# Two-layer encoder and two-layer decoder transformer over 256 tokens

A Trainium2 kernel in raw Bass, and a series of changes to it. Each change is traced through the code, then its result is given.

The kernel keeps the residual `h` in SBUF and runs two encoder layers (ffn, mix, cross, ffn), a final norm and two hybrid decoder layers, with the encoder and the decoder each a loop on every compute engine. SP streams weight slabs into a ring of five, PE projects into eight PSUM banks, ACT evaluates table functions and copies, DVE does elementwise work and residual adds, and GpSimd prepares mask and start tiles. Each `Worker` counts its own `tell` increments per named semaphore, and `wait(sig, k)` waits for the count at the start of the scope plus k, with loop trips added from the loop register. Every block starts with a norm: ACT squares `h`, PE sums over features, ACT forms the reciprocal root with Ln and Exp, and DVE scales. Every block ends in `add_residual`, which reads four PSUM banks, adds them to four pairs of `h` slices and tells "h" four times.

## The inputs

The reference program's inputs, by name, type and shape:

~~~text
x: float32 [1, 256, 1024]
mem: float32 [1, 256, 1024]
ffn1_norm: float32 [2, 1024]
ffn1_w_in: float32 [2, 1024, 5632]
ffn1_w_out: float32 [2, 2816, 1024]
mix_norm: float32 [2, 1024]
w_in: float32 [2, 1024, 3592]
conv_w: float32 [2, 4, 1536]
a_log: float32 [2, 4]
dt_bias: float32 [2, 4]
sb_out_norm: float32 [2, 512]
gdn_out_norm: float32 [2, 128]
w_out: float32 [2, 1024, 1024]
xattn_norm: float32 [2, 1024]
mem_norm: float32 [2, 1024]
xattn_w_q: float32 [2, 1024, 1024]
xattn_w_kv: float32 [2, 1024, 2048]
xattn_w_o: float32 [2, 1024, 1024]
ffn2_norm: float32 [2, 1024]
ffn2_w_in: float32 [2, 1024, 5632]
ffn2_w_out: float32 [2, 2816, 1024]
final_norm: float32 [1024]
norm_g_2: float32 [2, 1024]
w_in_2: float32 [2, 1024, 7058]
b_f_2: float32 [2, 6]
b_gate_2: float32 [2, 3072]
moba_qk_g_2: float32 [2, 2, 64]
nsa_q_g_2: float32 [2, 64]
nsa_k_g_2: float32 [2, 3, 64]
fox_qk_g_2: float32 [2, 2, 64]
cmp_pe_2: float32 [2, 2, 32, 64]
cmp_w1_2: float32 [2, 2, 2048, 256]
cmp_w2_2: float32 [2, 2, 256, 64]
w_up_moba_2: float32 [2, 384, 1024]
w_up_nsa_2: float32 [2, 256, 1024]
w_up_fox_2: float32 [2, 384, 1024]
w_out_2: float32 [2, 1024, 1024]
~~~

## The kernel

This version passes the check below. Parts that the changes do not touch are left out, as marked.

~~~python
from contextlib import ExitStack, contextmanager
import numpy as np
import concourse.bass as bass
from concourse import mybir
F32 = mybir.dt.float32
F32R = mybir.dt.float32r
ALU = mybir.AluOpType
AF = mybir.ActivationFunctionType
AX = mybir.AxisListType.X
P = 128
T = 256
D = 1024
KD = D // P
LAYERS = 2
FF = 2816
KF = FF // P
EPS = 1e-6
BLOCKS = 16
SLAB = BLOCKS * P
RING = 5
ENC_SLABS, DEC_SLABS = 100, 40
ENC_ROUNDS, DEC_ROUNDS = ENC_SLABS // RING, DEC_SLABS // RING
SLABS = LAYERS * (ENC_SLABS + DEC_SLABS)
SB_HEADS, GH = 8, 4
XH = 4
LEVELS = 7
NH = 4
NCMP = (T - 32) // 16 + 1
TRI = 3 * P
BIG = 1e30
HEAD_LEN, BODY = 7, 5
BODIES = (KF - HEAD_LEN) // BODY
HALF = BLOCKS // 2
HALVES, AHEAD = 5, 3
FFN_SLABS = 3 * KF * KD // BLOCKS
assert BODY == RING and 2 * BODY % HALVES == 0 and HALF == KD and RING == HALVES
PAIRS, ROPED = 8, 5
# ... lines 38 to 44 left out
    def __call__(self, table, name):
        a, b = self.at[name]
        return table[:, a:b]
CONST = Columns(ones=P, eps=1, pad=7, ident=P, bones=P, le=P, ge=P, level=LEVELS * P, rot=P, sbm=TRI, sbn=TRI, causal=TRI,
                cmpn=2 * NCMP, cmpm=2 * NCMP, cos=T, sin=T, final=KD)
FIRST = P + 8
ENC = Columns(g_ffn1=KD, g_mix=KD, g_x=KD, g_mem=KD, g_ffn2=KD, conv=48, g_sb=4, g_gdn=1, alog=GH, dt=GH, wab=KD * 8)
DEC = Columns(g_n=KD, wgf=KD * 18, bgate=24, qkg=2 * PAIRS, pe=32, w2k=256, w2v=128, kcg=1, bf=6)
SHARED = dict(x_hi="qk", w_hi="m_sq", w_lo="m_n", x_lo="za", part_used="v_full",
# ... lines 54 to 59 left out
    def __init__(self, old=None):
        self.old, self.now = old, {}
    def total(self, path, sig):
        return self.old.now.get((path, sig), 0)
    def before(self, path, sig):
        return self.old.now.get((path, sig, "before"), 0)
# ... lines 66 to 72 left out
    def scope(self, name, times=None):
        k = self.names[-1].get(name, 0)
        self.names[-1][name] = k + 1
        path = self.stack[-1][0] + (f"{name}{k}",)
        for sig, n in self.done[-1].items():
            self.c.now[(path, sig, "before")] = n
        for level in (self.names, self.done, self.waited):
            level.append({})
        if times is None:
            self.stack.append((path, None))
            yield None
        else:
            with self.e.Fori(0, times) as i:
                self.stack.append((path, i))
                yield i
        self.stack.pop()
        self.waited.pop()
        self.names.pop()
        inner = self.done.pop()
        for sig, n in inner.items():
            self.c.now[(path, sig)] = n
            self.done[-1][sig] = self.done[-1].get(sig, 0) + n * (times or 1)
        if self.last:
            self.last = (self.last[0], len(self.stack), self.done[-1].get(self.last[0], 0))
    def wait(self, sig, k=0):
        sig = SHARED.get(sig, sig)
        if k <= self.waited[-1].get(sig, -99):
            return
        self.waited[-1][sig] = k
        if not self.c.old:
            return
        v = k
        for path, _ in self.stack[1:]:
            v += self.c.before(path, sig)
        fixed = v
        for path, reg in self.stack[1:]:
            if reg is not None and self.c.total(path, sig):
                v = reg * self.c.total(path, sig) + v
        if isinstance(v, int) and v == 0:
            return
        assert fixed >= 0, (self.name, sig, k, self.stack[-1][0])
        self.e.wait_ge(self.sems(sig), v)
    def tell(self, ins, sig=None):
        sig = SHARED.get(sig, sig) or self.name + "_step"
        ins.then_inc(self.sems(sig), 1)
        self.done[-1][sig] = self.done[-1].get(sig, 0) + 1
        self.last = (sig, len(self.stack), self.done[-1][sig])
    def own(self):
        sig, depth, n = self.last
        self.wait(sig, n if depth == len(self.stack) else 0)
def build_program(nc, counts, arrays, out):
    with ExitStack() as ctx:
        def sb(name, *shape):
            return ctx.enter_context(nc.sbuf_tensor(name, [P, *shape], F32))
        made = {}
        def sems(name):
            if name not in made:
                made[name] = ctx.enter_context(nc.semaphore(name))
            return made[name]
        bank = [ctx.enter_context(nc.psum_tensor(f"bank{i}", [P, 512], F32)) for i in range(8)]
# ... lines 133 to 140 left out
        def C(name):
            return CONST(const, name)
        def tiles(ap, n):
            return ap.rearrange("p (a b) -> p a b", a=n)
        def repeat(ap, n):
            return ap.unsqueeze(1).broadcast_to([ap.shape[0], n, ap.shape[1]])
        def spread(ap, n):
            return ap.unsqueeze(2).broadcast_to([ap.shape[0], ap.shape[1], n])
# ... lines 149 to 218 left out
        class Stream:
            def __init__(self, w, base):
                self.w, self.base, self.n, self.loop, self.first = w, base, 0, None, False
                self.start = self.told = 0
            def block(self, wide=1):
                slab, pos = divmod(self.n, BLOCKS)
                assert pos + wide <= BLOCKS
                if pos == 0:
# ... lines 227 to 229 left out
                    self.w.e.wait_ge(sems(f"slab_ready{slab % RING}"), rnd * 16 + 16)
                    self.first = True
                self.n += wide
                return ring[:, slab % RING, pos * P:(pos + wide) * P]
        def block_parts(w):
# ... lines 235 to 238 left out
            return [x[:, c:c + P] for x in w_parts] + [pos == 0, half + 1 - w.told]
        def mm(pe, out_, lhsT, rhs, start=True, stop=True, tell=None, stream=None):
            ins = nc.tensor.matmul(out_, lhsT, rhs, start=start, stop=stop, skip_group_check=True)
            if stream is not None and stream.first:
                assert tell is None
                pe.tell(ins, "slab_used")
                stream.first = False
            elif tell:
                pe.tell(ins, tell)
# ... lines 248 to 252 left out
        def project(pe, w, rhs, nk, b, tell, each=None, half=2, part=None):
            for j in range(half) if part is None else (part,):
                for k in range(nk):
                    if each:
                        pe.wait(each, k + 1)
                    blk = w.block()
                    mm(pe, bank[b][:, j * T:(j + 1) * T], blk, rhs[:, k, :], k == 0, k == nk - 1,
                       tell if (j == half - 1 and k == nk - 1) else None, w)
        def project_split(pe, w, rhs, nk, b, tell, each=None):
            for j in range(2):
                o = bank[b][:, j * T:(j + 1) * T]
                for k in range(nk):
# ... lines 265 to 269 left out
                    x_hi, x_lo = (x[:, k * T:(k + 1) * T] for x in rhs)
                    mm(pe, o, w_hi, x_hi, k == 0, False, None, w)
                    mm(pe, o, w_hi, x_lo, False, False, "part_used" if fresh else None)
                    mm(pe, o, w_lo, x_hi, False, k == nk - 1, tell if (j == 1 and k == nk - 1) else None)
        def project_tokens(pe, w, lhs, b, wide, lo, tell, each=None, ks=range(KD)):
            for k in ks:
# ... lines 276 to 281 left out
        def act(a, dst, src, func, tell=None, **kw):
            a.tell(nc.scalar.activation(dst, src, func, **kw), tell)
        def rsqrt(a, dst, src, scale, tell, after_ln=None):
            act(a, dst, src, AF.Ln, after_ln, bias=C("eps"), scale=scale)
            a.own()
            act(a, dst, dst, AF.Exp, tell, scale=-0.5)
        def tt(d, out_, a, b, op, tell=None):
            d.tell(d.e.tensor_tensor(out_, a, b, op), tell)
        def ts(d, out_, a, s1, op0, s2=None, op1=None, tell=None):
            if op1 is None:
                d.tell(d.e.tensor_scalar(out_, a, s1, None, op0), tell)
            else:
                d.tell(d.e.tensor_scalar(out_, a, s1, s2, op0, op1), tell)
        def stt(d, out_, a, s, b, op0, op1, tell=None):
            d.tell(nc.vector.scalar_tensor_tensor(out=out_, in0=a, scalar=s, in1=b, op0=op0, op1=op1), tell)
        def sigmoid_tail(d, e, tell=None):
            ts(d, e, e, 1.0, ALU.add)
            d.own()
            d.tell(nc.vector.reciprocal(e, e), tell)
            d.own()
        def norm_pe(pe):
            for k in range(KD):
                pe.wait("x_sq", k // 2 + 1)
                mm(pe, bank[7][:, 0:T], ones, sq[:, k, :], k == 0, k == KD - 1, "x_sum" if k == KD - 1 else None)
        def norm_act(a, between=lambda: None):
            a.wait("h", 0)
            for j in range(4):
                act(a, sq[:, 2 * j:2 * j + 2, :], h[:, 2 * j:2 * j + 2, :], AF.Square, "x_sq")
            between()
            a.wait("x_sum", 1)
            rsqrt(a, rstd[:, :], bank[7][:, 0:T], 1.0 / D, "x_rstd")
        def norm_dve(d, gain, dst, tell="x_n"):
            d.wait("x_rstd", 1)
            for k in range(KD):
                stt(d, dst[:, k, :], h[:, k, :], gain[:, k:k + 1], rstd[:, :], ALU.mult, ALU.mult, tell)
        def add_residual(d, banks, scale, full):
            for j, b in enumerate(banks):
                d.wait(full, j + 1)
                hj = h[:, 2 * j:2 * j + 2, :]
                stt(d, hj, tiles(bank[b][:, :], 2), scale, hj, ALU.mult, ALU.add, "h")
        block = ctx.enter_context(nc.Block())
        @block.sync
        def _(e):
            sp = Worker(e, "sp", sems, counts)
            for dst, src in ((h[:, :, :], arrays["x"]), (const[:, 0:FIRST], arrays["const"][:, 0:FIRST]),
                             (enc_par[:, :, :], arrays["enc"])):
                e.dma_start(dst, src).then_inc(sems("loaded"), 16)
            for s in range(RING):
                e.dma_start(ring[:, s, :], arrays["w"][s]).then_inc(sems(f"slab_ready{s}"), 16)
            for dst, src in ((const[:, FIRST:], arrays["const"][:, FIRST:]), (memT, arrays["mem"]),
                             (dec_par[:, :, :], arrays["dec"])):
                e.dma_start(dst, src).then_inc(sems("loaded_rest"), 16)
            with e.Fori(1, SLABS // RING) as r:
                for s in range(RING):
                    e.wait_ge(sems("slab_used"), r * RING + (s - RING + 2))
                    e.dma_start(ring[:, s, :], arrays["w"][r * RING + s]).then_inc(sems(f"slab_ready{s}"), 16)
            sp.wait("h", 1 + LAYERS * 16 + KD + LAYERS * 4)
            e.dma_start(out, h[:, :, :]).then_inc(sems("stored"), 16)
            e.wait_ge(sems("stored"), 16)
        def ffn_pe(pe, w):
            with pe.scope("ffn"):
                norm_pe(pe)
                w.start = w.n
                for f in range(HEAD_LEN):
                    if f >= 5:
                        pe.wait("ff", f - 4)
                    project_split(pe, w, x_parts, KD, f % 5, "gu_full", "x_lo" if f == 0 else None)
                with pe.scope("body", BODIES):
                    w.told = 2 * HEAD_LEN + AHEAD
                    for f in range(BODY):
                        pe.wait("ff", f - 3)
                        project_split(pe, w, x_parts, KD, (HEAD_LEN + f) % 5, "gu_full")
                w.told = 0
                w.n = w.start + KF * BLOCKS
                for b in (5, 6, 7, 0):
                    project_split(pe, w, a_parts, KF, b, "down_full", "ff" if b == 5 else None)
        def mixer_pe(pe, w):
            with pe.scope("mix"):
# ... lines 360 to 369 left out
                for k in range(KD):
                    pe.wait("m_sq", k // 2 + 1)
                    mm(pe, bank[7][:, 0:T], ones, sq[:, k, :], k == 0, k == KD - 1, "m_sum" if k == KD - 1 else None)
                def scores(i):
                    b, o = 2 + i % 2, (i % 2) * 64
# ... lines 375 to 380 left out
                def sums(i):
# ... lines 382 to 384 left out
                    if i >= 2:
                        pe.wait("c_out", i - 1)
                    mm(pe, bank[b][:, 0:T], C("ge"), s[:, 0:T], stop=False)
                    mm(pe, bank[b][:, P:T], ones, s[:, T:TRI], start=False)
                    mm(pe, bank[b][:, T:TRI], C("ge"), s[:, T:TRI], tell="c_full")
                def values(i):
# ... lines 391 to 394 left out
                    if i >= 4 and i % 2 == 0:
                        pe.wait("o_out", i // 2 - 1)
                    mm(pe, bank[b][o:o + 64, 0:T], vS[:, 0, i * 64:i * 64 + 64], a[:, 0:T], stop=False)
                    mm(pe, bank[b][o:o + 64, P:T], vS[:, 1, i * 64:i * 64 + 64], a[:, T:TRI], start=False,
                       tell="o_full" if i % 2 else "o_half")
                for i in range(SB_HEADS + 2):
# ... lines 401 to 410 left out
                for j in range(2):
                    pe.wait("o_sq", j + 1)
                    mm(pe, bank[4 + j][:, :], bones, sq[:, 2 * j:2 * j + 2, :], tell="os_full")
                left = list(range(24))
                def filler(n=1):
                    for _ in range(n):
                        if not left:
                            return
                        j = left.pop(0)
                        if j < 8:
                            if j in (0, 2):
                                pe.wait("g_out", 7 + j // 2)
                            elif j % 2 == 0:
                                pe.wait("f_out", j // 2 - 1)
                            project(pe, w, memn, KD, j // 2 % 2, "f_full", "m_n", part=j % 2)
                        else:
                            g, k = divmod(j - 8, KD)
                            pe.wait("f_out", 4 + 2 * g)
                            project_tokens(pe, w, memn, 0, 4, 0, "f_full", ks=(k,))
# ... lines 430 to 472 left out
                def cut(a, i):
                    return a[:, i * P:(i + 1) * P]
                def four(b, c, lhs, rhs, tell):
                    for i in range(GH):
                        mm(pe, cut(bank[b], i), cut(lhs, c * GH + i), cut(rhs, c * GH + i), tell=tell if i == GH - 1 else None)
# ... lines 478 to 510 left out
                for i in range(GH):
                    b, o = 6 + i // 2, (i % 2) * T
                    mm(pe, bank[b][:, o:o + P], cut(vn[:, 0, :], i), qkd[:, i, :])
                    mm(pe, bank[b][:, o + P:o + T], ss[:, i, :], qg[:, i, :], stop=False)
                    mm(pe, bank[b][:, o + P:o + T], cut(vn[:, 1, :], i), qkd[:, GH + i, :], start=False,
                       tell="go_full" if i % 2 else None)
                for j in range(2):
                    pe.wait("go_sq", j + 1)
                    mm(pe, bank[2 + j][:, :], ones, sq[:, 2 * j:2 * j + 2, :], tell="gs_full")
                filler(24)
                pe.wait("mixed", 6)
                for b in (4, 5, 0, 1):
                    if b == 0:
                        pe.wait("f_out", 8)
                    project(pe, w, mix, KD, b, "w_full")
        def cross_pe(pe, w):
            with pe.scope("cross"):
# ... lines 528 to 548 left out
                                          px[:, j % 2, t * T + m * P:t * T + (m + 1) * P],
                                          "t_full" if t == 1 and m == 1 else None)
                    if i >= 2:
                        j = i - 2
                        pe.wait("pt", j + 1)
                        if j:
                            pe.wait("xo", j)
                        for d in range(2):
                            for m in range(2):
                                mm(pe, bank[7][:, d * T:(d + 1) * T], vx[:, m, j * T + d * P:j * T + (d + 1) * P],
                                   ptx[:, j % 2, m * T:(m + 1) * T], m == 0, m == 1, "o_full" if d == 1 and m == 1 else None)
                pe.wait("xo", XH)
                for b in range(4):
                    project(pe, w, xo, KD, b, "w_full")
        def hybrid_pe(pe, w):
            with pe.scope("hybrid"):
                norm_pe(pe)
                for i in range(PAIRS + 2):
                    if i < PAIRS:
                        if i >= 2:
                            pe.wait("q_sq", i - 1)
                        project(pe, w, xn, KD, i % 2, "qk_full", "x_n")
                    if 1 <= i <= PAIRS:
                        pe.wait("q_sq", i)
                        if i >= 3:
# ... lines 574 to 608 left out
                def filler(n=2):
                    for _ in range(n):
                        if not left:
                            return
                        j, s = divmod(left.pop(0), 2)
                        if s == 0:
                            if j < 2:
                                pe.wait("z_out", 3 + j)
                            else:
                                pe.wait("gl_e", 2 * (j - 1))
                        project(pe, w, xn, KD, j % 2, "gl_full", part=s)
# ... lines 620 to 629 left out
                mm(pe, bank[4][:, 0:6], le, lf[:, 0, :])
                mm(pe, bank[4][:, 6:12], le, lf[:, 1, :], stop=False)
                mm(pe, bank[4][:, 6:12], ones, lf[:, 0, :], start=False, tell="fcol_full")
                filler()
                pe.wait("kc_sq", 1)
# ... lines 635 to 649 left out
                def scores(i):
# ... lines 651 to 654 left out
                    Q, K = qn[o:o + 64, q, :], qn[o:o + 64, k, :]
# ... lines 656 to 673 left out
                def values(i):
# ... lines 675 to 682 left out
                    if first and kind == "nsa":
                        mm(pe, o_[:, 0:T], vc[0:NCMP, :], ptc[0:NCMP, UNITS_HEAD[i], :], stop=False)
                    mm(pe, o_[:, 0:T], v[:, 0, vcol:vcol + 64], pt[:, 0:T], first and kind != "nsa", False)
                    mm(pe, o_[:, P:T], v[:, 1, vcol:vcol + 64], pt[:, T:TRI], False, last,
                       tell="o_full" if last and o else "o_part")
                n = len(UNITS)
# ... lines 689 to 716 left out
                for b in (6, 7, 0, 1):
                    project(pe, w, mg, KD, b, "w_full")
        @block.tensor
        def _(e):
            pe = Worker(e, "pe", sems, counts)
            e.wait_ge(sems("loaded"), 48)
            with pe.scope("encoder", LAYERS) as l:
                w = Stream(pe, l * ENC_ROUNDS)
                ffn_pe(pe, w)
                mixer_pe(pe, w)
                cross_pe(pe, w)
                ffn_pe(pe, w)
                assert w.n == ENC_SLABS * BLOCKS, w.n
            with pe.scope("final"):
                norm_pe(pe)
            with pe.scope("decoder", LAYERS) as l:
                w = Stream(pe, l * DEC_ROUNDS + LAYERS * ENC_ROUNDS)
                hybrid_pe(pe, w)
                assert w.n == DEC_SLABS * BLOCKS, w.n
        def ffn_act(a, rnd, slab0):
# ... lines 737 to 740 left out
                if u >= HALVES:
                    a.wait("part_used", u - HALVES + 2 - told)
                act(a, w_parts[0][:, c:c + HALF * P], ring[:, slab % RING, u % 2 * HALF * P:(u % 2 + 1) * HALF * P],
                    AF.Copy, "w_hi")
            def silu(f, k):
                a.wait("gu_full", k)
                act(a, ebuf[:, f % 5, :], bank[f % 5][:, 0:T], AF.Silu, "ff_e")
            with a.scope("ffn"):
                norm_act(a, lambda: [high(u, rnd) for u in range(AHEAD)])
                for k in range(KD):
                    a.wait("x_n", k + 1)
                    act(a, x_parts[0][:, k * T:(k + 1) * T], xn[:, k, :], AF.Copy, "x_hi")
                for f in range(HEAD_LEN):
                    if f:
                        silu(f - 1, f)
                    for u in range(2 * f + AHEAD, 2 * f + AHEAD + 2):
                        high(u, rnd)
                with a.scope("body", BODIES) as i:
                    for f in range(HEAD_LEN, HEAD_LEN + BODY):
                        silu(f - 1, f - HEAD_LEN)
                        for u in range(2 * f + AHEAD, 2 * f + AHEAD + 2):
                            high(u, i + rnd, 2 * HEAD_LEN)
                silu(KF - 1, KF)
                for u in range(2 * KF + AHEAD, 3 * KF):
                    high(u, rnd)
        def mixer_act(a):
            with a.scope("mix"):
                a.e.wait_ge(sems("loaded_rest"), 48)
                norm_act(a)
                for j in range(4):
                    a.wait("qk_full", j + 1)
                    act(a, (qT if j < 2 else kT)[:, 2 * (j % 2):2 * (j % 2) + 2, :], tiles(bank[j][:, :], 2), AF.Copy, tell="qk")
                for j in range(4):
                    act(a, sq[:, 2 * j:2 * j + 2, :], memT[:, 2 * j:2 * j + 2, :], AF.Square, "m_sq")
                for t in range(2):
                    a.wait("v_full", t + 1)
# ... lines 777 to 780 left out
                a.wait("x_n", KD)
                rsqrt(a, rstd[:, :], bank[7][:, 0:T], 1.0 / D, "m_rstd")
                a.wait("za", 2)
                act(a, zl, za, AF.Abs)
# ... lines 785 to 807 left out
                def output(j):
                    a.wait("o_full", j + 1)
                    act(a, yo[:, j, :], bank[6 + j % 2][:, 0:T], AF.Copy, "o_out")
# ... lines 811 to 820 left out
                            act(a, raw[:, 2 * i:2 * i + 2, 3:T + 3], src, AF.Copy, "g_out")
                        else:
                            act(a, zT[:, 2 * (i - 6):2 * (i - 6) + 2, :], src, AF.Copy, "g_out")
                    if i >= 4 and i % 2 == 0:
                        output((i - 4) // 2)
                a.own()
                for j in range(2):
                    act(a, sq[:, 2 * j:2 * j + 2, :], yo[:, 2 * j:2 * j + 2, :], AF.Square, "o_sq")
                for j in range(3):
                    a.wait("y", 2 * j + 2)
                    act(a, yc[:, 4 * j:4 * j + 4, :], yc[:, 4 * j:4 * j + 4, :], AF.Silu, "ys")
                act(a, zT, zT, AF.Silu, "gz_e")
                for j in range(2):
                    a.wait("os_full", j + 1)
                    rsqrt(a, rs[:, 2 * j:2 * j + 2, :], tiles(bank[4 + j][:, :], 2), 1.0 / 64, "os_rstd", "os_out")
                left = list(range(8))
                def filler(n=1):
                    for _ in range(n):
                        if not left:
                            return
                        j = left.pop(0)
                        a.wait("f_full", j + 1)
                        if j < 4:
                            act(a, kx[:, 2 * j:2 * j + 2, :], tiles(bank[j % 2][:, :], 2), AF.Copy, "f_out")
                        else:
                            g = (j - 4) // 2
                            act(a, vx[:, j % 2, g * 512:(g + 1) * 512], bank[j % 2][:, :], AF.Copy, "f_out")
                def squares(j):
                    act(a, sq[:, 4 * j:4 * j + 4, :], yc[:, 4 * j:4 * j + 4, :], AF.Square, "l_sq")
                for j in range(2):
                    squares(j)
# ... lines 852 to 855 left out
                for j in range(4):
                    a.wait("l_full", j + 1)
                    rsqrt(a, sq[:, 2 * j:2 * j + 2, :], tiles(bank[7 - j % 2][:, :], 2), 1.0, "l_rstd", "l_ln")
                filler(2)
                for lv in range(LEVELS):
# ... lines 861 to 870 left out
                act(a, vn[:, 1, :], bank[5][:, :], AF.Copy, "vn")
                a.wait("mixed", 4)
                for j in range(2):
                    a.wait("go_full", j + 1)
                    act(a, yo[:, 2 * j:2 * j + 2, :], tiles(bank[6 + j][:, :], 2), AF.Copy)
                    act(a, sq[:, 2 * j:2 * j + 2, :], tiles(bank[6 + j][:, :], 2), AF.Square, "go_sq")
                for j in range(2):
                    a.wait("gs_full", j + 1)
                    rsqrt(a, rs[:, 2 * j:2 * j + 2, :], tiles(bank[2 + j][:, :], 2), 1.0 / P, "gs_rstd")
                filler(8)
        def cross_act(a):
            with a.scope("cross"):
                norm_act(a)
                def query(i):
                    a.wait("q_full", i + 1)
                    act(a, qx[:, 2 * i:2 * i + 2, :], tiles(bank[i][:, :], 2), AF.Copy, "q")
                query(0)
                for i in range(XH + 2):
                    if i + 1 < XH:
                        query(i + 1)
                    if i < XH:
                        a.wait("mx", i + 1)
                        if i >= 2:
                            a.wait("t_full", i - 1)
                        for t in range(2):
                            act(a, px[:, i % 2, t * T:(t + 1) * T], bank[4 + i % 2][:, t * T:(t + 1) * T], AF.Exp, "p",
                                bias=nm[:, i % 2, t:t + 1], scale=1.0 / 16, accum_out=sm[:, i % 2, t:t + 1])
                    if 1 <= i <= XH:
                        a.wait("t_full", i)
                        if i >= 3:
                            a.wait("o_full", i - 2)
                        act(a, ptx[:, (i - 1) % 2, :], bank[6][:, :], AF.Copy, "pt")
                    if i >= 2:
                        j = i - 2
                        a.wait("o_full", j + 1)
                        act(a, xo[:, 2 * j:2 * j + 2, :], tiles(bank[7][:, :], 2), AF.Copy, "xo")
        def hybrid_act(a):
            with a.scope("hybrid"):
                norm_act(a)
                for i in range(PAIRS + 1):
                    if i < PAIRS:
# ... lines 912 to 918 left out
                    if i >= 1:
                        j = i - 1
                        a.wait("qs_full", j + 1)
                        rsqrt(a, rs2[:, j % 2, :], bank[2 + j % 2][:, :], 1.0 / 64, "q_rstd", "q_ln")
                a.wait("kv_full", 1)
                act(a, kvc, bank[6][:, 0:T], AF.Copy, "kvc")
# ... lines 925 to 936 left out
                act(a, ft, xf, AF.Abs)
                a.own()
                act(a, ft, ft, AF.Exp, scale=-1.0)
                a.own()
                act(a, ft, ft, AF.Ln, "ft", bias=1.0)
                for j in range(4):
                    a.wait("z_full", j + 1)
                    u = j % 2
                    act(a, zb[:, 2 * j:2 * j + 2, :], tiles(bank[u][:, :], 2), AF.Silu, "z_out")
                for kv in range(2):
                    a.wait("hid_full", kv + 1)
                    act(a, hid[:, 2 * kv:2 * kv + 2, :], tiles(bank[5 + kv][:, 0:2 * NCMP], 2), AF.Silu, "hid_e")
                left = list(range(12))
                def filler(n=1):
                    for _ in range(n):
                        if not left:
                            return
                        j = left.pop(0)
                        a.wait("gl_full", j + 1)
                        for s in range(2):
                            act(a, gts[:, 2 * j + s, :], bank[j % 2][:, s * T:(s + 1) * T], AF.Identity, "gl_e",
                                bias=DEC(dpar, "bgate")[:, 2 * j + s:2 * j + s + 1])
                filler()
                a.wait("kc_full", 1)
                act(a, kcr, bank[2][:, 0:NCMP], AF.Copy)
# ... lines 962 to 967 left out
                a.wait("kcs_full", 1)
                rsqrt(a, kcs, bank[5][:, 0:NCMP], 1.0 / 64, "kcs_rstd", "kcs_ln")
                filler()
                a.wait("pc_d", 1)
# ... lines 972 to 1002 left out
        def _(e):
            a = Worker(e, "act", sems, counts)
            e.wait_ge(sems("loaded"), 48)
            with a.scope("encoder", LAYERS) as l:
                ffn_act(a, l * ENC_ROUNDS, 0)
                mixer_act(a)
                cross_act(a)
                ffn_act(a, l * ENC_ROUNDS, ENC_SLABS - FFN_SLABS)
            with a.scope("final"):
                norm_act(a)
            with a.scope("decoder", LAYERS):
                hybrid_act(a)
        def ffn_dve(d, gain, slab0):
            def low(u, told=0):
                slab, c = slab0 + u // 2, u % HALVES * HALF * P
                d.wait("w_hi", u + 1 - told)
                tt(d, w_parts[1][:, c:c + HALF * P], ring[:, slab % RING, u % 2 * HALF * P:(u % 2 + 1) * HALF * P],
                   w_parts[0][:, c:c + HALF * P].bitcast(F32), ALU.subtract, "w_lo")
            def silu_mul(f, at0, k):
                d.wait("ff_e", k)
                e, x_hi, x_lo = ebuf[:, f % 5, :], a_parts[0][:, bass.ds(at0, T)], a_parts[1][:, bass.ds(at0, T)]
                tt(d, e, e, bank[f % 5][:, T:2 * T], ALU.mult)
                d.own()
                d.tell(nc.vector.tensor_copy(x_hi, e))
                d.own()
                tt(d, x_lo, e, x_hi.bitcast(F32), ALU.subtract, "ff")
            with d.scope("ffn"):
                d.wait("h", 0)
                for u in range(AHEAD):
                    low(u)
                d.wait("x_rstd", 1)
                for k in range(KD + 2):
                    if k < KD:
                        stt(d, xn[:, k, :], h[:, k, :], gain[:, k:k + 1], rstd[:, :], ALU.mult, ALU.mult, "x_n")
                    if k >= 2:
                        c = (k - 2) * T
                        d.wait("x_hi", k - 1)
                        tt(d, x_parts[1][:, c:c + T], xn[:, k - 2, :], x_parts[0][:, c:c + T].bitcast(F32),
                           ALU.subtract, "x_lo")
                for f in range(HEAD_LEN):
# ... lines 1043 to 1052 left out
                for u in range(2 * KF + AHEAD, 3 * KF):
                    low(u)
                add_residual(d, (5, 6, 7, 0), 0.5, "down_full")
        def mixer_dve(d):
            with d.scope("mix"):
# ... lines 1058 to 1063 left out
                for k in range(KD):
                    stt(d, memn[:, k, :], memT[:, k, :], ENC(epar, "g_mem")[:, k:k + 1], rstd[:, :], ALU.mult, ALU.mult, "m_n")
                d.wait("zl", 1)
                stt(d, zl, za, 0.0, zl, ALU.max, ALU.add)
# ... lines 1068 to 1072 left out
                d.own()
                d.tell(nc.vector.reciprocal(bt, bt), "gg")
                def softplus(i):
                    u = i % 2
# ... lines 1077 to 1117 left out
                for j in range(4):
                    d.wait("l_rstd", j + 1)
                    y = yc[:, 2 * j:2 * j + 2, :]
                    stt(d, y, y, P ** -0.5 if j < 2 else 1.0, sq[:, 2 * j:2 * j + 2, :], ALU.mult, ALU.mult, "qkn")
                d.own()
                for c in range(2):
# ... lines 1124 to 1156 left out
                for j in range(2):
# ... lines 1158 to 1162 left out
                    tt(d, mix[:, 4 + 2 * j:6 + 2 * j, :], y, zT[:, 2 * j:2 * j + 2, :], ALU.mult, "mixed")
                add_residual(d, (4, 5, 0, 1), 1.0, "w_full")
        def cross_dve(d):
            with d.scope("cross"):
                norm_dve(d, ENC(epar, "g_x"), xn)
                for i in range(XH + 1):
                    if i < XH:
                        u = i % 2
                        d.wait("s_full", i + 1)
                        d.tell(nc.vector.reduce_max(mx[:, u, 0:2], tiles(bank[4 + u][:, :], 2), AX))
                        d.own()
                        ts(d, nm[:, u, 0:2], mx[:, u, 0:2], -1.0 / 16, ALU.mult, tell="mx")
                    if i >= 1:
                        j, u = i - 1, (i - 1) % 2
                        d.wait("p", 2 * j + 2)
                        d.tell(nc.vector.reciprocal(sm[:, u, 2:4], sm[:, u, 0:2]))
                        d.own()
                        for t in range(2):
                            p = px[:, u, t * T:(t + 1) * T]
                            ts(d, p, p, sm[:, u, 2 + t:3 + t], ALU.mult, tell="pn")
                add_residual(d, (0, 1, 2, 3), 1.0, "w_full")
        def hybrid_dve(d):
            with d.scope("hybrid"):
                norm_dve(d, DEC(dpar, "g_n"), xn)
                gain = DEC(dpar, "qkg")
                for i in range(PAIRS + 1):
                    if i < PAIRS:
                        d.wait("q_rstd", i + 1)
                        for s in range(2):
                            stt(d, qn[:, 2 * i + s, :], raw2[:, i % 2, s * T:(s + 1) * T], gain[:, 2 * i + s:2 * i + s + 1],
                                rs2[:, i % 2, s * T:(s + 1) * T], ALU.mult, ALU.mult, "qn")
                    if 1 <= i <= ROPED:
                        j, u = i - 1, (i - 1) % 2
# ... lines 1196 to 1229 left out
                d.own()
                d.tell(nc.vector.reduce_max(mc, pc, AX))
                d.own()
                tt(d, pc, pc, mc.unsqueeze(2).broadcast_to([P, 2 * NH, NCMP]), ALU.subtract, "pc_d")
                d.wait("pc_e", 1)
                d.tell(nc.vector.reduce_sum(smc, pc, AX))
                d.own()
                d.tell(nc.vector.reciprocal(smc, smc))
                tt(d, p4, p4, repeat(C("cmpm"), NH), ALU.mult)
                d.own()
# ... lines 1240 to 1243 left out
                for i in range(n + 3):
                    if i < n:
# ... lines 1246 to 1258 left out
                        d.own()
                        d.tell(nc.vector.reduce_max(mx2[:, u, 0:1], s2[:, u, 0:P], AX))
                        d.tell(nc.vector.reduce_max(mx2[:, u, 1:2], s2[:, u, P:TRI], AX))
                        d.own()
                        ts(d, nm2[:, u, :], mx2[:, u, :], -1.0, ALU.mult, tell="nm")
                    if 1 <= i <= n:
                        j, u = i - 1, (i - 1) % 2
                        d.wait("p", j + 1)
                        d.tell(nc.vector.reciprocal(rc2[:, u, :], sm2[:, u, :]))
                        d.own()
                        if UNITS[j][0] == "nsa":
# ... lines 1270 to 1280 left out
                for br in range(3):
                    for j in range(4):
# ... lines 1283 to 1286 left out
                        g, o = gts[:, 8 * br + 2 * j:8 * br + 2 * j + 2, :], mg[:, 2 * j:2 * j + 2, :]
                        if br == 0:
                            tt(d, o, y, g, ALU.mult, "up_out")
                        else:
                            tt(d, g, y, g, ALU.mult, "up_out")
                            d.own()
                            tt(d, o, o, g, ALU.add, "merged" if br == 2 else None)
                add_residual(d, (6, 7, 0, 1), 1.0, "w_full")
        @block.vector
        def _(e):
            d = Worker(e, "dve", sems, counts)
            e.wait_ge(sems("loaded"), 48)
            d.tell(nc.vector.memset(rstd[:, 0:1], 0.0), "h")
            with d.scope("encoder", LAYERS) as l:
                d.tell(nc.vector.tensor_copy(epar[:, :], enc_par[:, l, :]), "par")
                d.own()
                ffn_dve(d, ENC(epar, "g_ffn1"), 0)
                mixer_dve(d)
                cross_dve(d)
                ffn_dve(d, ENC(epar, "g_ffn2"), ENC_SLABS - FFN_SLABS)
            with d.scope("final"):
                norm_dve(d, C("final"), h, "h")
            with d.scope("decoder", LAYERS) as l:
                d.tell(nc.vector.tensor_copy(dpar[:, :], dec_par[:, l, :]), "par")
                d.own()
                hybrid_dve(d)
        @block.gpsimd
        def _(e):
            g = Worker(e, "pool", sems, counts)
            e.wait_ge(sems("loaded"), 48)
            with g.scope("encoder", LAYERS):
                with g.scope("ffn"):
                    pass
                with g.scope("mix"):
                    g.e.wait_ge(sems("loaded_rest"), 48)
                    g.wait("x_n", KD)
                    tt(g, raw[:, :, 0:3], tiles(ident[:, 0:36], 12), tiles(ident[:, 0:36], 12), ALU.subtract, "raw0")
                    g.wait("gg", 1)
                    tt(g, gm, repeat(le, 8), spread(gg, P), ALU.mult, "gm")
                    tt(g, bm, repeat(ident, 8), spread(bt, P), ALU.mult, "bm")
                    g.wait("y", 6)
                    for x in (xx, xt):
                        tt(g, tiles(x, 8), repeat(ident, 8), repeat(ones, 8), ALU.mult, "start")
                    g.wait("lt", 2)
                    for lv in range(LEVELS):
                        if lv >= 2:
                            g.wait("y_full", 2 * (lv - 1))
                        m = C("level")[:, lv * P:(lv + 1) * P]
                        tt(g, tiles(ct[:, lv % 2, :], 8), lt, repeat(m, 8), ALU.mult, "ct")
                with g.scope("cross"):
                    pass
                with g.scope("ffn"):
                    pass
            with g.scope("final"):
                pass
            with g.scope("decoder", LAYERS):
                with g.scope("hybrid"):
                    g.wait("lf", 1)
                    for j in range(6):
                        u = j % 2
                        if j >= 2:
                            g.wait("row_full", j - 1)
                        cols = [lf[:, t, j:j + 1].broadcast_to([P, P]) for t in range(2)]
                        tt(g, fm[:, u, 0:P], le, cols[0], ALU.mult)
                        tt(g, fm[:, u, P:T], ones, cols[0], ALU.mult)
                        tt(g, fm[:, u, T:TRI], le, cols[1], ALU.mult, "fm")
FOX0 = 14
UNITS = ([("moba", j // 2, 3 + j // 2, (j % 2) * 64, 64 * j, j // 2, True, True) for j in range(6)]
         + [u for j in range(NH) for u in (
             ("nsa", 6 + j // 2, 8, (j % 2) * 64, 384, 3 + j // 2, True, False),
             ("nsa", 6 + j // 2, 9, (j % 2) * 64, 448, 3 + j // 2, False, True))]
         + [("fox", 10 + j // 2, 13 + j // 2, (j % 2) * 64, 64 * j, 5 + j // 2, True, True) for j in range(6)])
UNITS_HEAD = {6 + 2 * j + s: j for j in range(NH) for s in range(2)}
def constants(final_norm):
    f = np.float32
    c = np.zeros((P, CONST.n), f)
    def put(name, v):
        a, b = CONST.at[name]
        c[:, a:b] = np.asarray(v, f).reshape(P, b - a)
    r = np.arange(P)
    row, col = r[:, None], r[None, :]
    put("ident", row == col)
    put("ones", np.ones((P, P)))
    put("bones", row // 64 == col // 64)
    put("le", row <= col)
# ... lines 1372 to 1405 left out
def per_feature(v):
    return np.asarray(v).reshape(-1, P).T
def pack(cols, **parts):
    return np.concatenate([np.asarray(parts[n]).reshape(P, b - a) for n, (a, b) in cols.at.items()], 1)
def by_tile(w):
    k, n = w.shape
    return w.reshape(k // P, P, n // P, P).transpose(2, 0, 1, 3).reshape(-1, P, P)
def by_row(w):
    k, n = w.shape
    return w.reshape(k // P, P, n // P, P).transpose(0, 2, 1, 3).reshape(-1, P, P)
def gate_up(w):
    return np.concatenate([by_tile(w[:, :FF]).reshape(KF, KD, P, P), by_tile(w[:, FF:]).reshape(KF, KD, P, P)],
                          1).reshape(-1, P, P)
# ... lines 1419 to 1425 left out
SPLITS = dict(mq=384, mk=384, mv=384, mz=384, nq=256, kc=64, vc=64, ksl=64, vsl=64, kw=64, vw=64, ng=12, nz=256,
# ... lines 1427 to 1469 left out
def kernel(**inputs):
# ... lines 1471 to 1474 left out
    for _ in range(2):
        nc = bacc.Bacc("TRN2", target_bir_lowering=False, num_devices=1)
        aps = {n: nc.dram_tensor(f"in_{n}", a.shape, F32, kind="ExternalInput").ap() for n, a in arrays.items()}
        out = nc.dram_tensor("out", (P, KD, T), F32, kind="ExternalOutput").ap()
# ... lines 1479 to 1484 left out
~~~

## The check

Each version is built for the chip and then run in the instruction-level simulator with its race detector on. The run must end, and the outputs must be finite and agree with the reference within bounds. A version can fail by a data race (a PSUM bank conflict among them), a semaphore race, a deadlock, NaN or inf, wrong values, a read of memory that it has not written, or a refusal by the build. The simulator fills memory that was never written with NaN and refuses most reads of bytes that still belong to an earlier tile.

## Change 1, to the kernel above

~~~diff
--- before.py
+++ after.py
@@ -302,14 +302,16 @@
         def norm_pe(pe):
             for k in range(KD):
                 pe.wait("x_sq", k // 2 + 1)
-                mm(pe, bank[7][:, 0:T], ones, sq[:, k, :], k == 0, k == KD - 1, "x_sum" if k == KD - 1 else None)
-        def norm_act(a, between=lambda: None):
-            a.wait("h", 0)
+                mm(pe, bank[3][:, 0:T], ones, sq[:, k, :], k == 0, k == KD - 1, "x_sum" if k == KD - 1 else None)
+        def norm_act(a, between=lambda: None, load=True):
             for j in range(4):
+                a.wait("h", j - 3)
                 act(a, sq[:, 2 * j:2 * j + 2, :], h[:, 2 * j:2 * j + 2, :], AF.Square, "x_sq")
+            if load:
+                nc.scalar.preload_act_table_set("natural_log_exp_and_others")
             between()
             a.wait("x_sum", 1)
-            rsqrt(a, rstd[:, :], bank[7][:, 0:T], 1.0 / D, "x_rstd")
+            rsqrt(a, rstd[:, :], bank[3][:, 0:T], 1.0 / D, "x_rstd")
         def norm_dve(d, gain, dst, tell="x_n"):
             d.wait("x_rstd", 1)
             for k in range(KD):
@@ -335,7 +337,7 @@
                 for s in range(RING):
                     e.wait_ge(sems("slab_used"), r * RING + (s - RING + 2))
                     e.dma_start(ring[:, s, :], arrays["w"][r * RING + s]).then_inc(sems(f"slab_ready{s}"), 16)
-            sp.wait("h", 1 + LAYERS * 16 + KD + LAYERS * 4)
+            sp.wait("h", 4 + LAYERS * 16 + KD + LAYERS * 4)
             e.dma_start(out, h[:, :, :]).then_inc(sems("stored"), 16)
             e.wait_ge(sems("stored"), 16)
         def ffn_pe(pe, w):
@@ -558,7 +560,7 @@
                                 mm(pe, bank[7][:, d * T:(d + 1) * T], vx[:, m, j * T + d * P:j * T + (d + 1) * P],
                                    ptx[:, j % 2, m * T:(m + 1) * T], m == 0, m == 1, "o_full" if d == 1 and m == 1 else None)
                 pe.wait("xo", XH)
-                for b in range(4):
+                for b in (0, 1, 2, 7):
                     project(pe, w, xo, KD, b, "w_full")
         def hybrid_pe(pe, w):
             with pe.scope("hybrid"):
@@ -750,6 +752,7 @@
                 for k in range(KD):
                     a.wait("x_n", k + 1)
                     act(a, x_parts[0][:, k * T:(k + 1) * T], xn[:, k, :], AF.Copy, "x_hi")
+                nc.scalar.preload_act_table_set("silu_and_others")
                 for f in range(HEAD_LEN):
                     if f:
                         silu(f - 1, f)
@@ -830,6 +833,7 @@
                     a.wait("y", 2 * j + 2)
                     act(a, yc[:, 4 * j:4 * j + 4, :], yc[:, 4 * j:4 * j + 4, :], AF.Silu, "ys")
                 act(a, zT, zT, AF.Silu, "gz_e")
+                nc.scalar.preload_act_table_set("natural_log_exp_and_others")
                 for j in range(2):
                     a.wait("os_full", j + 1)
                     rsqrt(a, rs[:, 2 * j:2 * j + 2, :], tiles(bank[4 + j][:, :], 2), 1.0 / 64, "os_rstd", "os_out")
@@ -946,6 +950,7 @@
                 for kv in range(2):
                     a.wait("hid_full", kv + 1)
                     act(a, hid[:, 2 * kv:2 * kv + 2, :], tiles(bank[5 + kv][:, 0:2 * NCMP], 2), AF.Silu, "hid_e")
+                nc.scalar.preload_act_table_set("natural_log_exp_and_others")
                 left = list(range(12))
                 def filler(n=1):
                     for _ in range(n):
@@ -1027,7 +1032,7 @@
                 d.own()
                 tt(d, x_lo, e, x_hi.bitcast(F32), ALU.subtract, "ff")
             with d.scope("ffn"):
-                d.wait("h", 0)
+                d.own()
                 for u in range(AHEAD):
                     low(u)
                 d.wait("x_rstd", 1)
@@ -1180,7 +1185,7 @@
                         for t in range(2):
                             p = px[:, u, t * T:(t + 1) * T]
                             ts(d, p, p, sm[:, u, 2 + t:3 + t], ALU.mult, tell="pn")
-                add_residual(d, (0, 1, 2, 3), 1.0, "w_full")
+                add_residual(d, (0, 1, 2, 7), 1.0, "w_full")
         def hybrid_dve(d):
             with d.scope("hybrid"):
                 norm_dve(d, DEC(dpar, "g_n"), xn)
@@ -1296,7 +1301,8 @@
         def _(e):
             d = Worker(e, "dve", sems, counts)
             e.wait_ge(sems("loaded"), 48)
-            d.tell(nc.vector.memset(rstd[:, 0:1], 0.0), "h")
+            for c in range(4):
+                d.tell(nc.vector.memset(rstd[:, c:c + 1], 0.0), "h")
             with d.scope("encoder", LAYERS) as l:
                 d.tell(nc.vector.tensor_copy(epar[:, :], enc_par[:, l, :]), "par")
                 d.own()
~~~

The change moves the norm sum to bank[3], the fourth cross output to bank[7], waits for "h" one quarter at a time, adds activation table preloads, and signals "h" four times at the start. Two things are to be checked: whether every earlier access to bank[3] is finished before norm_pe writes it, and whether each "h" count, in norm_act and sp.wait, covers the slices then read.

After the diff `add_residual` reads banks 5, 6, 7, 0 in ffn, 4, 5, 0, 1 in mix, 0, 1, 2, 7 in cross and 6, 7, 0, 1 in hybrid, so never bank[3]. In ffn, `silu_mul` reads `bank[f % 5]` and passes `d.own()` before DVE reaches its "h" tells. In mix and hybrid, `rsqrt` reads bank[3] and passes `a.own()` before ACT reaches the next Square. In cross, `query(3)` precedes the "xo" copies on ACT. Any other reader, printed or left out, stands before the same points, because ACT and DVE run their queues in strict order. The "x_sq" that releases norm_pe therefore follows all of them. bank[7] is free for the fourth cross output, because `pe.wait("xo", XH)` follows ACT's copies out of it.

Each `add_residual` tells "h" once per pair of slices, so `a.wait("h", j - 3)` means that pairs 0 to j are written, and Square j reads pair j. After `final`, eight tells cover one slice each; the same waits mean 5, 6, 7 and 8 slices done, against 2, 4, 6 and 8 needed. The four memsets make the first waits 1 to 4. The total is 4 + 32 + 8 + 8 = 52, which is the value in `sp.wait`.

Verdict: it passes the check.

Result: the version passed the check.

## Change 2, on top of change 1

~~~diff
--- before.py
+++ after.py
@@ -302,7 +302,7 @@
         def norm_pe(pe):
             for k in range(KD):
                 pe.wait("x_sq", k // 2 + 1)
-                mm(pe, bank[3][:, 0:T], ones, sq[:, k, :], k == 0, k == KD - 1, "x_sum" if k == KD - 1 else None)
+                mm(pe, bank[7][:, 0:T], ones, sq[:, k, :], k == 0, k == KD - 1, "x_sum" if k == KD - 1 else None)
         def norm_act(a, between=lambda: None, load=True):
             for j in range(4):
                 a.wait("h", j - 3)
@@ -311,7 +311,7 @@
                 nc.scalar.preload_act_table_set("natural_log_exp_and_others")
             between()
             a.wait("x_sum", 1)
-            rsqrt(a, rstd[:, :], bank[3][:, 0:T], 1.0 / D, "x_rstd")
+            rsqrt(a, rstd[:, :], bank[7][:, 0:T], 1.0 / D, "x_rstd")
         def norm_dve(d, gain, dst, tell="x_n"):
             d.wait("x_rstd", 1)
             for k in range(KD):
@@ -560,7 +560,7 @@
                                 mm(pe, bank[7][:, d * T:(d + 1) * T], vx[:, m, j * T + d * P:j * T + (d + 1) * P],
                                    ptx[:, j % 2, m * T:(m + 1) * T], m == 0, m == 1, "o_full" if d == 1 and m == 1 else None)
                 pe.wait("xo", XH)
-                for b in (0, 1, 2, 7):
+                for b in range(4):
                     project(pe, w, xo, KD, b, "w_full")
         def hybrid_pe(pe, w):
             with pe.scope("hybrid"):
@@ -884,7 +884,7 @@
                 filler(8)
         def cross_act(a):
             with a.scope("cross"):
-                norm_act(a)
+                norm_act(a, load=False)
                 def query(i):
                     a.wait("q_full", i + 1)
                     act(a, qx[:, 2 * i:2 * i + 2, :], tiles(bank[i][:, :], 2), AF.Copy, "q")
@@ -1185,7 +1185,7 @@
                         for t in range(2):
                             p = px[:, u, t * T:(t + 1) * T]
                             ts(d, p, p, sm[:, u, 2 + t:3 + t], ALU.mult, tell="pn")
-                add_residual(d, (0, 1, 2, 7), 1.0, "w_full")
+                add_residual(d, (0, 1, 2, 3), 1.0, "w_full")
         def hybrid_dve(d):
             with d.scope("hybrid"):
                 norm_dve(d, DEC(dpar, "g_n"), xn)
~~~

The change returns the norm sum to bank[7] and the cross output to banks 0 to 3 on both sides, and skips the preload in cross_act, keeping the quarter-by-quarter "h" waits. Two things are to be checked: whether add_residual has finished reading bank[7] before norm_pe first writes it, and whether cross_act runs Ln and Exp under a table set that holds them.

The first ffn ends with `add_residual(d, (5, 6, 7, 0), 0.5, "down_full")`, so bank[7] is read at step j = 2, under the third of four "h" tells. The mixer's norm follows. ACT's first Square there waits with `a.wait("h", j - 3)` for j = 0, which is three tells short of the total and covers only step j = 0, the read of bank[5].

That Square tells "x_sq" 1, and norm_pe's first matmul waits for "x_sq" 1 alone before it writes bank[7]. The chain from DVE to PE thus ends at step j = 0, two DVE instructions before the read of bank[7]. PE has told all four "down_full" counts by itself and waits on nothing else of DVE. The matmul with start set and the DVE read of bank[7] are unordered on one bank across all 128 partitions.

In cross_act the skipped preload carries no semaphore, mixer_act leaves "natural_log_exp_and_others" requested, and the kernel above runs that Ln and Exp with no printed preload. The cross banks 0 to 3 agree on both sides. Writing bank[7] beside an unfinished `add_residual` breaks the version.

Verdict: it fails with a data race.

Result: the version failed with a data race.

~~~text
PsumBankConflict: PSUM bank conflict (core 0): PE WRITE(bank7) and the earlier DVE READ(bank7) both use PSUM bank 7, partitions 0-31, and nothing orders them: the earlier instruction is DVE instruction #156 and engine PE is only synchronized with DVE instructions through #154. Two engines may not access one 2048-byte PSUM bank within the same 32-partition quadrant at the same time, reads included and whether or not their bytes overlap (here partitions 0-127 on DVE and 0-127 on PE): the bank is one single-ported RAM per partition and the hardware does not arbitrate. On trn2 the NEFF runs to completion and NRT reports TRAINIUM_NC_ERROR_TYPE_PSUM_COLLISION (NRT_EXEC_COMPLETED_WITH_ERR, code 1004), a colliding read can return corrupted data and a colliding Activation or DVE write is mostly dropped; measured for every pairing of a PE write, an Activation read or write and a DVE read or write in one block, clean across quadrants and across banks. Order the two with a semaphore wait, or put them on different banks. (neuron-cc's scheduler fences such pairs, in a pass concourse does not run; Tile serializes the accesses to each PSUM bank.)
[cut]
~~~

## Change 3, on top of change 1

~~~diff
--- before.py
+++ after.py
@@ -311,7 +311,7 @@
                 nc.scalar.preload_act_table_set("natural_log_exp_and_others")
             between()
             a.wait("x_sum", 1)
-            rsqrt(a, rstd[:, :], bank[3][:, 0:T], 1.0 / D, "x_rstd")
+            rsqrt(a, rstd[:, :], bank[7][:, 0:T], 1.0 / D, "x_rstd")
         def norm_dve(d, gain, dst, tell="x_n"):
             d.wait("x_rstd", 1)
             for k in range(KD):
@@ -884,7 +884,7 @@
                 filler(8)
         def cross_act(a):
             with a.scope("cross"):
-                norm_act(a)
+                norm_act(a, load=False)
                 def query(i):
                     a.wait("q_full", i + 1)
                     act(a, qx[:, 2 * i:2 * i + 2, :], tiles(bank[i][:, :], 2), AF.Copy, "q")
~~~

The change makes the rsqrt in norm_act read bank[7] and skips the table preload in the norm of cross_act. Two things are to be checked: whether the table set left by mixer_act serves the Ln and Exp of cross_act, and whether the bank that rsqrt reads after "x_sum" holds the sum of squares written by norm_pe.

mixer_act calls `preload_act_table_set("natural_log_exp_and_others")` after its "gz_e" Silu, and the norm of cross_act uses Square, Ln and Exp. The call that `load=False` skips has no `tell` and no wait, and the kernel above runs the same functions there without any printed preload. This place changes neither counts nor values.

norm_pe accumulates `ones` times `sq` into `bank[3][:, 0:T]` and tells "x_sum" on k = 7. norm_act waits for "x_sum" 1 and then runs `rsqrt` on `bank[7][:, 0:T]`. The wait is met, but by a matmul into another bank.

The first such norm is that of the first ffn in encoder layer 0. Before it PE has issued nothing but the eight norm matmuls; the first writes to bank[7] are the down projections, which need "ff" and hence this very norm. ACT has only squared `h` and filled `w_parts`, and DVE has written `rstd`, `epar` and `w_parts`. Ln therefore reads a bank that the kernel has never written. On the chip it would take whatever an earlier kernel left there.

Verdict: it reads memory that it has not written, or goes out of bounds.

Result: the version read memory that it had not written, or went out of bounds.

~~~text
RuntimeError: Attempt to read data for psum tensor bank7 (id: 8) accessed memory that's uninitialized
~~~
